# A change to a kernel

A Trainium2 kernel in raw Bass. Each change is traced through the code before it is run; then its result is given, and at the end why.

## The inputs

From the reference program:

~~~python
D_MODEL = 1024
BATCH = 1
SEQ = 256
DEPTH = 2
CHUNK = 64
N_A_LAYERS = DEPTH // 2
N_B_LAYERS = DEPTH - N_A_LAYERS
HEAD_DIM = 64
SB_HEADS = D_MODEL // HEAD_DIM
SB_BLOCK = 128
SW_Q_HEADS = D_MODEL // HEAD_DIM
SW_KV_HEADS = max(1, SW_Q_HEADS // 8)
SW_WINDOW = 128
SW_WINDOW_CHUNKS = SW_WINDOW // CHUNK
ROPE_THETA = 10000.0
N_GROUPS = 4
EXPERTS_PER_GROUP = 8
TOP_K_IN_GROUP = 2
EXPERT_FF = D_MODEL // 2
RMS_EPS = 1e-6
NEG_INF = -1e30
kernel_name = "yoco_stickbreak_swa_sink_hmoe"
_drawn_inputs = setup_inputs
def setup_inputs(seed: int = 0) -> dict:
    key = jax.random.key(seed)
    ks = jax.random.split(key, 20)
    f32 = jnp.float32
    D, NA, NB, L = D_MODEL, N_A_LAYERS, N_B_LAYERS, DEPTH
    G, Eg, F = N_GROUPS, EXPERTS_PER_GROUP, EXPERT_FF
    def nrm(k, shape, scale):
        return jax.random.normal(k, shape, f32) * scale
    def gain(k, shape):
        return 1.0 + 0.02 * jax.random.normal(k, shape, f32)
    sb_w = SB_HEADS * HEAD_DIM
    q_w = SW_Q_HEADS * HEAD_DIM
    kv_w = 2 * SW_KV_HEADS * HEAD_DIM
    return {
        "x": jax.random.normal(ks[0], (BATCH, SEQ, D), f32),
        "a_norm": gain(ks[1], (NA, D)),
        "a_w_qkv": nrm(ks[2], (NA, D, 3 * sb_w), D ** -0.5),
        "a_w_o": nrm(ks[3], (NA, sb_w, D), sb_w ** -0.5),
        "kv_norm": gain(ks[4], (D,)),
        "kv_w": nrm(ks[5], (D, kv_w), D ** -0.5),
        "b_norm": gain(ks[6], (NB, D)),
        "b_w_q": nrm(ks[7], (NB, D, q_w), D ** -0.5),
        "b_sinks": nrm(ks[8], (NB, SW_Q_HEADS), 0.5),
        "b_w_o": nrm(ks[9], (NB, q_w, D), q_w ** -0.5),
        "ffn_norm": gain(ks[10], (L, D)),
        "moe_w_group": nrm(ks[11], (L, D, G), D ** -0.5),
        "moe_b_group": nrm(ks[12], (L, G), 0.01),
        "moe_w_router": nrm(ks[13], (L, D, G, Eg), D ** -0.5),
        "moe_b_router": nrm(ks[14], (L, G, Eg), 0.01),
        "moe_w_gate": nrm(ks[15], (L, G, Eg, D, F), D ** -0.5),
        "moe_w_up": nrm(ks[16], (L, G, Eg, D, F), D ** -0.5),
        "moe_w_down": nrm(ks[17], (L, G, Eg, F, D), F ** -0.5),
        "final_norm": gain(ks[18], (D,)),
    }
def setup_inputs(seed=0):
    import zlib
    import numpy as np
    out = dict(_drawn_inputs(seed))
    spreads = {}
    factors = {'kv_norm': 3.284,
     'b_norm': 7.267,
     'b_sinks': 8.0,
     'moe_b_router': 3.561,
     'final_norm': 2.909}
    for name, (base, spread) in spreads.items():
        noise = np.random.default_rng([zlib.crc32(name.encode()), seed]).standard_normal(out[name].shape)
        drawn = base * np.exp(spread * noise) if base else spread * noise
        out[name] = __import__('jax').numpy.asarray(drawn.astype(out[name].dtype))
    for name, factor in factors.items():
        out[name] = (out[name] * factor).astype(out[name].dtype)
    return out
~~~

## The kernel

This version passes the check below. Parts that the changes do not touch are left out, as marked.

~~~python
from contextlib import ExitStack
import numpy as np
import concourse.bass as bass
from concourse import mybir
F32 = mybir.dt.float32
BF16 = mybir.dt.bfloat16
I32 = mybir.dt.int32
U32 = mybir.dt.uint32
ALU = mybir.AluOpType
ACT = mybir.ActivationFunctionType
AX = mybir.AxisListType
P = 128
SEQ, D = 256, 1024
T = SEQ // P
KD = D // P
DH = 64
HEADS = D // DH
PAIRS = HEADS // 2
KVH = 2
CHUNK = 64
NCH = SEQ // CHUNK
NG, NE = 4, 8
EXP = NG * NE
NPAD = 8
NLOG = NPAD + EXP
FF = D // 2
CAP = 32
QUAD = P // CAP
RING = 12
SLOT = 4096
NQ = EXP // QUAD
SLOTS_QUAD = 3 * QUAD
N_A, N_B = 8, 5
WARM_START = 4
# ... lines 35 to 40 stand in the diff
N_GAIN = 5
A_ID = 0
A_GAIN = A_ID + P
A_REST = A_GAIN + N_GAIN * KD
# ... lines 45 to 51 stand in the diff
A_ROPE = A_TRI + N_TRI
C_COS, C_SIN, C_SINK = 0, T * DH, 2 * T * DH
N_ROPE = C_SINK + PAIRS
N_SMALL = A_ROPE + N_ROPE
# ... lines 56 to 59 left out
def bc(ap, axis, n):
    shape = list(ap.shape)
    assert shape[axis] == 1
    shape[axis] = n
    return ap.broadcast_to(shape)
def in_slots(w, cols):
    w = np.asarray(w)[..., cols]
    k = w.shape[-2] // P
    return np.moveaxis(w.reshape(w.shape[:-2] + (k, P, w.shape[-1])), -3, -2)
def attention_slots(qkv, o):
    slots = [in_slots(qkv, slice(2 * D + 512 * i, 2 * D + 512 * (i + 1))) for i in range(2)]
    for i in range(4):
        cols = np.r_[256 * i:256 * (i + 1), D + 256 * i:D + 256 * (i + 1)]
        slots.append(in_slots(qkv, cols))
    slots += [in_slots(o, slice(512 * i, 512 * (i + 1))) for i in range(2)]
    return np.stack([a.reshape(P, SLOT) for a in slots])
def window_slots(kv, q, o):
    first = np.zeros((P, SLOT), np.float32)
    first[:, 0:KD * 256] = in_slots(kv, slice(0, 256)).reshape(P, -1)
    slots = [first]
    for w in (q, o):
        slots += [in_slots(w, slice(512 * i, 512 * (i + 1))).reshape(P, SLOT) for i in range(2)]
    return np.stack(slots)
def expert_slots(gate, up, down):
    both = np.stack([in_slots(gate, slice(None)), in_slots(up, slice(None))], 3)
    both = both.reshape(NG, NE, P, 2, 2, KD // 2, FF).transpose(0, 1, 4, 2, 3, 5, 6)
    last = in_slots(down, slice(None)).reshape(NG, NE, 1, P, SLOT)
    both = both.reshape(NG, NE, 2, P, SLOT)
    return np.concatenate([both, last], 2).reshape(3 * EXP, P, SLOT)
def small_parameters(a_norm, ffn_norm, kv_norm, b_norm, w_group, w_router, b_group, b_router, sinks):
    a = np.zeros((P, N_SMALL), np.float32)
    shape_constants(a)
    for i, g in enumerate((a_norm[0], ffn_norm[0], kv_norm, b_norm[0], ffn_norm[1])):
        a[:, A_GAIN + KD * i:A_GAIN + KD * (i + 1)] = np.asarray(g).reshape(KD, P).T
    for l in range(2):
        r = np.zeros((P, KD, NLOG), np.float32)
        r[:, :, 0:NG] = in_slots(w_group[l], slice(None))
        r[:, :, NPAD:] = in_slots(np.asarray(w_router[l]).reshape(D, EXP), slice(None))
        a[:, A_ROUTER + KD * NLOG * l:A_ROUTER + KD * NLOG * (l + 1)] = r.reshape(P, KD * NLOG)
        b = a[:, A_BIAS + NLOG * l:A_BIAS + NLOG * (l + 1)]
        b[:, NG:NPAD] = -3.0e38
        b[:, 0:NG] = b_group[l]
        b[:, NPAD:] = np.asarray(b_router[l]).reshape(EXP)
    for i in range(2):
        a[DH * i:DH * (i + 1), A_ROPE + C_SINK:N_SMALL] = np.asarray(sinks[0])[i::2]
    return a
def shape_constants(a):
    row, col = np.arange(P)[:, None], np.arange(P)[None, :]
# ... lines 108 to 113 stand in the diff
        ang = (np.arange(P) + P * t).astype(np.float32)[:, None] * inv[None, :].astype(np.float32)
        cos, sin = np.cos(ang), np.sin(ang)
        a[:, A_ROPE + C_COS + DH * t:A_ROPE + C_COS + DH * (t + 1)] = np.concatenate([cos, cos], 1)
        a[:, A_ROPE + C_SIN + DH * t:A_ROPE + C_SIN + DH * (t + 1)] = np.concatenate([-sin, sin], 1)
    a[:, A_IOTA:A_IOTA + CAP] = np.arange(CAP)
    a[:, A_THR:A_THR + N_THR] = CAP * (1 + np.arange(N_THR))
def build(nc, x, x_t, small_in, w_a, w_moe0, w_b, w_moe1, final_norm, out):
    w_moe = (w_moe0, w_moe1)
    ctx = ExitStack()
    with ctx:
        def sb(name, shape, dt=F32):
            return ctx.enter_context(nc.sbuf_tensor(name, shape, dt))
        def sem(name):
            return ctx.enter_context(nc.semaphore(name))
        ring = sb("ring", [P, RING, SLOT])
        h = sb("h", [P, T, D])
        xT = sb("xT", [P, KD, SEQ])
        oT = sb("oT", [P, KD, SEQ])
        par = sb("par", [P, N_FIXED])
        sil = sb("sil", [P, 2, P])
        hT = sb("hT", [P, 2, P])
        counting = sb("counting", [P, 2, P], BF16)
# ... lines 136 to 142 stand in the diff
        expo = sb("expo", [P, 1])
        one = sb("one", [P, 1])
# ... lines 145 to 151 stand in the diff
        xg = xT[:, 0:KD // 2, :].rearrange("p k n -> p (k n)").rearrange("p (k n) -> p k n", k=KD)
        def cutter(flat, size):
            at = [0]
            def cut(n):
# ... lines 156 to 161 left out
        qT = cut(2 * SEQ).rearrange("p (b q) -> p b q", b=2)
        kT = cut(2 * SEQ).rearrange("p (b k) -> p b k", b=2)
# ... lines 164 to 175 left out
        kdup = cut(KVH * SEQ).rearrange("p (h k) -> p h k", h=KVH)
# ... lines 177 to 186 left out
        pT = xT[:, :, :].rearrange("p k n -> p (k n)").rearrange(
            "p (b m n) -> p b m n", b=2, m=PAIRS)
        flat_o = oT[:, :, :].rearrange("p k n -> p (k n)")
        cut = cutter(flat_o, KD * SEQ)
# ... lines 191 to 210 stand in the diff
        acc = ps[:, 0:4, :].rearrange("p c (t n) -> p t c n", t=T)
# ... lines 212 to 217 stand in the diff
        diag_done = sem("diag_done")
        rstd_row = sem("rstd_row")
        normed = sem("normed")
        landed = [sem(f"landed{i}") for i in range(RING)]
# ... lines 222 to 231 left out
        var_done = sem("var_done")
        rstd_done = sem("rstd_done")
# ... lines 234 to 237 left out
        vchain = sem("vchain")
# ... lines 239 to 265 left out
        max_done = sem("max_done")
        p_exp = sem("p_exp")
        p_done = sem("p_done")
        pt_psum = sem("pt_psum")
# ... lines 270 to 275 stand in the diff
        member_done = sem("member_done")
        rank_psum = sem("rank_psum")
        routed = sem("routed")
        selg_done = sem("selg_done")
        sel_done = sem("sel_done")
# ... lines 281 to 284 left out
        xg_done = sem("xg_done")
# ... lines 286 to 293 left out
        summed = sem("summed")
# ... lines 295 to 304 left out
        def wait_a(eng, i):
            eng.wait_ge(landed[A_AT[i]], 16)
        def wait_b(eng, i, its):
            b = B_AT[i]
            eng.wait_ge(landed[b], its * (16 * PER[0][b]) + 16 * (IN_A[b] + 1))
        def wait_m(eng, layer, s, its, lit):
            b = MOE_AT[layer][s]
            here = 16 * (IN_A[b] + layer * IN_B[b] + MOE_AT[layer][0:s].count(b) + 1)
            if layer == 0:
                eng.wait_ge(landed[b], lit * (16 * PER[0][b]) + here)
            else:
                eng.wait_ge(landed[b], its * (16 * PER[0][b]) + lit * (16 * PER[1][b]) + here)
        def quarters(rows, t, half):
            return rows[:, t, D // 2 * half:D // 2 * (half + 1)].rearrange("p (c n) -> p c n", c=2)
        def xt_bank(n, t):
            return 2 * t + (4 if n == 2 else 0)
        def rows_stand(eng, n, t):
            if n == 0:
                eng.wait_ge(x_in[t], 16)
            elif n % 2:
                eng.wait_ge(h_done, 4 * (n // 2) + 2 * (t + 1))
            else:
# ... lines 327 to 333 stand in the diff
                    quad(g, eng.snap(lit + before), lit)
# ... lines 335 to 340 stand in the diff
                eng.reg_mov(bound, n)
            return n
        @block.sync
        def _(sp_):
# ... lines 345 to 351 left out
            sp_.dma_start(par[:, 0:A_REST], small_in[:, 0:A_REST]).then_inc(const_in, 16)
            flat_xt = xT[:, :, :].rearrange("p k n -> p (k n)")
            for i, (k0, k1) in enumerate(FIRST_BLOCKS):
                r = slice(SEQ * k0, SEQ * k1)
                sp_.dma_start(flat_xt[:, r], x_t[:, r]).then_inc(xt_in[i], 16)
                r = slice(512 * k0, 512 * k1)
# ... lines 358 to 362 left out
            sp_.dma_start(par[:, A_REST:N_FIXED], small_in[:, A_REST:N_FIXED]).then_inc(params_in, 16)
            for i in range(2, N_A):
                load(A_AT[i], w_a[i])
            def load_layer(layer, before):
                def load_quad(g, its, lit):
                    for s in range(SLOTS_QUAD):
                        src = w_moe[layer][bass.ds(g * SLOTS_QUAD + s, 1)].rearrange("a p n -> (a p) n")
                        load(MOE_AT[layer][s], src, its, layer * RING + s + 1)
                return passes(sp_, layer, before, load_quad)
            n1 = load_layer(0, 0)
            its = sp_.snap(n1 * NQ)
# ... lines 374 to 378 left out
            n2 = load_layer(1, its)
            sp_.wait_ge(freed, sp_.snap((n1 + n2) * NQ) * SLOTS_QUAD + RING + 1)
# ... lines 381 to 388 left out
        def _(pool):
# ... lines 390 to 394 left out
            nc.gpsimd.memset(qT[:, :, :], 0.0).then_inc(zeroed, 1)
# ... lines 396 to 408 left out
            def free_experts(layer, before):
                pool.wait_ge(counted, layer + 1)
                nc.gpsimd.tensor_copy(npass[:, layer:layer + 1], cnt[:, 1:2]).then_inc(routed, 1)
# ... lines 412 to 427 left out
            nc.gpsimd.tensor_scalar(counting[:, 1, :], nones, -1.0, None, ALU.mult).then_inc(prepared, 1)
# ... lines 429 to 434 left out
            n1 = free_experts(0, 0)
# ... lines 436 to 441 left out
            for i in range(4):
                t, half = i // 2, i % 2
                pool.wait_ge(rope_dve, i + 1)
                r = q_rows[:, t, 512 * half:512 * (half + 1)]
                nc.gpsimd.tensor_tensor(r, r, ropes[:, half, :], ALU.add).then_inc(rope_done, 1)
# ... lines 447 to 459 left out
        def _(act):
            after_attention = ps[:, 5:7, :].rearrange("p b n -> p (b n)")
            def square(n, t, its=None):
                rows = h[:, t, :]
                unread = (v_rows[:, t, :], after_attention, q_rows[:, t, :], after_attention,
                          flat_x[:, t, :])[n]
                if n == 4:
                    sums_stand(act, its)
                    rows = acc[:, t, :, :]
# ... lines 469 to 486 left out
            nc.scalar.memzero(idx8[:, 0, 0, 0:1]).then_inc(y_act, 1)
# ... lines 488 to 490 left out
            def store_qt(m):
# ... lines 492 to 494 left out
                nc.scalar.activation(qT[:, m % 2, :], ps[:, 0, 0:SEQ], ACT.Copy).then_inc(qt_stored, 1)
# ... lines 496 to 517 left out
            def moe(layer, before):
# ... lines 519 to 526 left out
                def quad(g, it, lit):
                    for k in range(KD):
                        act.wait_ge(xg_psum, it * KD + (k + 1))
                        nc.scalar.activation(xg[:, k, :], ps[:, B_XG[k % 2], 0:QUAD * CAP], ACT.Copy,
                                             scale=gain[:, gi, k:k + 1]).then_inc(xg_done, 1)
                    for e in range(QUAD):
                        b = e % 2
                        if e % 2:
                            act.wait_ge(selt_psum, it * (QUAD // 2) + (e // 2 + 1))
                            nc.scalar.activation(selT.rearrange("p x t n -> p (x t n)"), ps[:, B_SEL, :],
                                                 ACT.Copy).then_inc(selt_done, 1)
                        act.wait_ge(gu_psum, it * QUAD + (e + 1))
                        nc.scalar.activation(sil[:, b, :], ps[:, B_GU, 0:P], ACT.Silu
                                             ).then_inc(silu_done, 1)
                        act.wait_ge(ht_psum, it * QUAD + (e + 1))
                        nc.scalar.activation(hT[:, b, :], ps[:, B_HT, 0:P], ACT.Copy).then_inc(ht_done, 1)
                        act.wait_ge(y_psum, it * QUAD + (e + 1))
                        nc.scalar.activation(yq, ps[:, B_Y, 0:D // 4], ACT.Copy).then_inc(y_act, 1)
                return passes(act, layer, before, quad)
            n1 = moe(0, 0)
# ... lines 547 to 555 left out
            def store_q(i):
                act.wait_ge(qt_psum, i + 1)
                t, m0 = i // 2, 4 * (i % 2)
                nc.scalar.activation(qbd[0:DH, m0:m0 + 4, :, 0, :],
                                     ps[0:DH, i, :].rearrange("p (m c q) -> p m c q", m=4, c=2),
# ... lines 561 to 589 left out
            store_q(2)
            store_q(3)
            exp_scores(2)
            exp_scores(3)
            store_pT(2)
            store_pT(3)
            n2 = moe(1, its)
            for t in range(T):
                square(4, t, act.snap((n1 + n2) * NQ))
        @block.vector
        def _(dve):
            chain = [0]
            def link(ins):
                chain[0] += 1
                ins.then_inc(vchain, 1)
                dve.wait_ge(vchain, chain[0])
            def mark(ins):
                chain[0] += 1
                ins.then_inc(vchain, 1)
                return chain[0]
            V = nc.vector
            def store_transposed(n, gains):
                for t in range(T):
                    dve.wait_ge(xt_psum, T * (n - 1) + t + 1)
                    for gi, dst in gains:
                        src = ps[:, xt_bank(n, t) + 1, :].rearrange("p (k q) -> p k q", k=4)
                        d = dst[:, 4:8, P * t:P * (t + 1)]
                        if gi is None:
                            last = V.tensor_copy(d, src)
                        else:
                            last = V.tensor_tensor(d, src, bc(gain[:, gi, 4:8].unsqueeze(2), 2, P), ALU.mult)
                    last.then_inc(xt_dve, 1)
            V.memset(cnt[:, :], 0.0)
            dve.wait_ge(const_in, 16)
            for i, (k0, k1) in enumerate(FIRST_BLOCKS):
                dve.wait_ge(xt_in[i], 16)
                for k in range(k0, k1):
                    last = V.tensor_scalar(xTa[:, k, :], xT[:, k, :], gain[:, 0, k:k + 1], None, ALU.mult)
                last.then_inc(gained, 1)
            for t in range(T):
                dve.wait_ge(rstd_done, t + 1)
                V.tensor_scalar(diag[:, t, :], ident, ss[:, 2, t:t + 1], -1.0, ALU.mult, ALU.mult
                                ).then_inc(diag_done, 1)
            def store_v(i):
                t, half = i % 2, i // 2
                dve.wait_ge(v_psum, i + 1)
                V.tensor_scalar(v_rows[:, t, 512 * half:512 * (half + 1)], ps[:, 4 + i, :],
                                ss[:, 2, t:t + 1], None, ALU.mult).then_inc(v_done, 1)
# ... lines 638 to 648 left out
            for i in range(PAIRS + 3):
                if i < PAIRS:
# ... lines 651 to 653 left out
                    V.tensor_tensor(kT[:, i % 2, ::-1], ps[:, 1, 0:SEQ], bc(one[:, :], 1, SEQ), ALU.mult
                                    ).then_inc(kt_stored, 1)
                if 0 <= i - 1 < PAIRS:
                    m = i - 1
                    dve.wait_ge(leave_done, m + 1)
                    for a in range(2):
                        last = V.tensor_tensor_scan(leave[:, a, :], leave[:, a, :], first_key, 0.0,
                                                    ALU.mult, ALU.add)
                    link(last)
# ... lines 663 to 665 left out
                    for first, n in ((0, P), (P, SEQ)):
                        r = slice(first, first + n)
                        last = V.tensor_tensor(w_rows[:, :, r][:, :, ::-1], leave[:, :, r], take[:, :, r],
                                               ALU.mult)
                    last.then_inc(w_done, 1)
                if 0 <= i - 3 < PAIRS:
                    m = i - 3
                    dve.wait_ge(o_psum, m + 1)
                    V.tensor_copy(oT[:, m, :], ps[:, 6 + m % 2, 0:SEQ]).then_inc(o_done, 1)
            def add_attention(layer, i):
                r = slice(512 * (i % 2), 512 * (i % 2 + 1))
                dve.wait_ge(wo_psum, 4 * layer + i + 1)
                V.tensor_tensor(h[:, i // 2, r], h[:, i // 2, r], ps[:, WO_BANKS[layer][i], :], ALU.add
                                ).then_inc(h_done, 1)
            for i in range(4):
                add_attention(0, i)
# ... lines 682 to 687 stand in the diff
                for t in range(T):
                    last = V.scalar_tensor_tensor(out=logit[:, t, :], in0=lg[:, t, :],
                                                  scalar=ss[:, 2, t:t + 1], in1=rbias[:, layer, :],
                                                  op0=ALU.mult, op1=ALU.add)
                link(last)
                for t in range(T):
                    last = V.max(gtop8[:, t, :], logit[:, t, 0:NPAD])
                link(last)
                V.tensor_tensor(gexp[:, :, :], logit[:, :, 0:NG], spread(gtop8[:, :, 0:1], NG), ALU.subtract
                                ).then_inc(gsub_done, 1)
# ... lines 698 to 781 stand in the diff
                    last.then_inc(selw_done, 1)
                    V.tensor_scalar(rank[:, :, cols], rank[:, :, cols], float(-CAP), None, ALU.add)
                    for e in range(QUAD):
                        b = e % 2
# ... lines 786 to 792 stand in the diff
                sums_stand(dve, its)
                V.tensor_copy(quarters(h, t, 1), acc[:, t, 2:4, :]).then_inc(added[t], 1)
            store_transposed(2, [(2, xTkv), (3, xT)])
            def rope(dst, src, tmp, t, nh):
                hd = DH // 2
                for o, i, c0, c in ((dst, src, C_COS, slice(0, DH)),
                                    (tmp[:, :, 0:hd], src[:, :, hd:DH], C_SIN, slice(0, hd)),
                                    (tmp[:, :, hd:DH], src[:, :, 0:hd], C_SIN, slice(hd, DH))):
                    angles = angles_sinks[:, c0 + DH * t + c.start:c0 + DH * t + c.stop]
                    last = V.scalar_tensor_tensor(out=o, in0=i, scalar=ss[:, 2, t:t + 1],
                                                  in1=bc(angles.unsqueeze(1), 1, nh),
                                                  op0=ALU.mult, op1=ALU.mult)
                return last
            def rope_q(i):
# ... lines 807 to 809 left out
                t, half = i // 2, i % 2
                rope(*(a.rearrange("p (h d) -> p h d", h=8)
                       for a in (q_rows[:, t, 512 * half:512 * (half + 1)], ps[:, 6 + half, :],
                                 ropes[:, half, :])), t, 8).then_inc(rope_dve, 1)
            def store_q(i):
                dve.wait_ge(qt_psum, i + 1)
                t, m0 = i // 2, 4 * (i % 2)
                V.tensor_scalar(qbd[DH:P, m0:m0 + 4, :, 1, :],
                                ps[DH:P, i, :].rearrange("p (m c q) -> p m c q", m=4, c=2),
                                SCALE, None, ALU.mult).then_inc(qt_dve, 1)
# ... lines 820 to 832 left out
            def normalise(c):
# ... lines 834 to 838 left out
                V.tensor_tensor(pB[:, b, :, 0:w], pB[:, b, :, 0:w],
                                bc(sumB[:, b, :].unsqueeze(2), 2, w), ALU.mult).then_inc(p_done, 1)
# ... lines 841 to 888 left out
            for t in range(T):
# ... lines 890 to 892 left out
                for half in range(2):
                    gains = fgain[:, D // 2 * half:D // 2 * (half + 1)].rearrange("p (c n) -> p c n", c=2)
                    V.scalar_tensor_tensor(out=quarters(h, t, half), in0=acc[:, t, 2 * half:2 * half + 2, :],
                                           scalar=ss[:, 2, t:t + 1], in1=gains, op0=ALU.mult, op1=ALU.mult
                                           ).then_inc(out_done, 1)
        @block.tensor
        def _(pe):
            MM = nc.tensor.matmul
            def warm(bank, count):
                for _ in range(count):
                    MM(ps[:, bank, 2 * P:4 * P], ident, par[:, 0:2 * P], start=True, stop=True)
# ... lines 904 to 908 left out
                                                   h[:, t, P * k:P * (k + 1)], ident)
                    last.then_inc(xt_psum, 1)
            def xt_stands(n, t):
                pe.wait_ge(xt_act, T * (n - 1) + t + 1)
                pe.wait_ge(xt_dve, T * (n - 1) + t + 1)
            pe.wait_ge(zeroed, 1)
            for _ in range(WARM_START):
                MM(ps[:, 7, 0:SEQ], qT[:, 0, 0:P], qT[:, 0, :], start=True, stop=True)
            def project_v(half, k, t):
                wv = slot(A_AT[half]).rearrange("p (k n) -> p k n", k=KD)
                return MM(ps[:, 4 + 2 * half + t, :], xTa[:, k, P * t:P * (t + 1)], wv[:, k, :],
                          start=k == 0, stop=k == KD - 1)
            for i, (k0, k1) in enumerate(FIRST_BLOCKS):
                pe.wait_ge(gained, i + 1)
                if k1 == KD:
# ... lines 924 to 926 left out
                for k in range(k0, k1):
# ... lines 928 to 932 left out
            for t in range(T):
# ... lines 934 to 936 left out
                if t == 0:
                    pe.wait_ge(tri_in, 16)
                    pe.wait_ge(diag_done, T)
                    for u in range(T):
                        last = MM(ps[:, B_ROW, P * u:P * (u + 1)], nones, diag[:, u, :], start=True, stop=True)
                    last.then_inc(rstd_row, 1)
            def project_out(layer, i, its=None, m0=0, m1=KD):
                t, half = i // 2, i % 2
                if m0 == 0 and layer == 0:
                    wait_a(pe, 6 + half)
                elif m0 == 0:
                    wait_b(pe, 3 + half, its)
                w = slot(B_AT[3 + half] if layer else A_AT[6 + half]).rearrange("p (m n) -> p m n", m=KD)
                for m in range(m0, m1):
                    last = MM(ps[:, WO_BANKS[layer][i], :], oT[:, m, P * t:P * (t + 1)], w[:, m, :],
# ... lines 952 to 954 left out
            for i in range(PAIRS + 3):
                if i < PAIRS:
# ... lines 957 to 960 left out
                    for j, stored in enumerate((qt_stored, kt_stored)):
                        if m:
                            pe.wait_ge(stored, m)
                        for k in range(KD):
                            c0 = 256 * j + P * (m % 2)
# ... lines 966 to 974 left out
                if 0 <= i - 1 < PAIRS:
# ... lines 976 to 982 left out
                    for z, r in heads:
                        MM(z[:, 0:P], qT[r, b, 0:P], kT[r, b, P:SEQ], start=True, stop=True,
                           skip_group_check=True)
                    for z, r in heads:
                        last = MM(z[:, P:3 * P], qT[r, b, P:SEQ], kT[r, b, :], start=True, stop=True,
                                  skip_group_check=True)
# ... lines 989 to 1004 left out
                if 0 <= i - 3 < PAIRS:
# ... lines 1006 to 1010 left out
                    for kt in range(2):
                        for a in range(2):
                            hd = 2 * m + a
                            last = MM(ps[DH * a:DH * (a + 1), 6 + b, P * kt:SEQ],
                                      v_rows[:, kt, DH * hd:DH * (hd + 1)],
                                      wA[:, b, a, SEQ * kt:SEQ if kt == 0 else SEQ + P],
                                      start=kt == 0, stop=kt == 1, skip_group_check=True)
# ... lines 1018 to 1025 left out
            pe.wait_ge(o_done, PAIRS)
            for i, m0 in enumerate((6, 6, 6, 0)):
                project_out(0, i, None, m0)
            def moe(layer, before):
                transpose_rows(1 + 2 * layer)
# ... lines 1031 to 1052 stand in the diff
                    for t in range(T):
                        for c in range(4):
                            r = slice(CAP * c, CAP * (c + 1))
                            last = MM(acc[:, t, c, :], selT[r, e % 2, t, :], yq[r, :], start=False,
# ... lines 1057 to 1063 stand in the diff
                                pe.wait_ge(xg_done, it * KD + (k - 1))
                            for t in range(T):
                                last = MM(ps[:, B_XG[k % 2], 0:QUAD * CAP], h[:, t, P * k:P * (k + 1)],
                                          selg[:, t, :], start=t == 0, stop=t == T - 1)
                            last.then_inc(xg_psum, 1)
                    def gate_up(e, half):
                        s = 3 * e + half
# ... lines 1071 to 1078 stand in the diff
                                          w[:, :, k, P * j:P * (j + 1)],
                                          start=kk == 0, stop=kk == KD - 1, skip_group_check=True)
                        last.then_inc(gu_psum if half else gu_half, 1)
                    def keep_warm(e, i):
# ... lines 1083 to 1089 stand in the diff
                        pe.wait_ge(selw_done, it + 1)
                        for x in range(2):
                            for t in range(T):
                                at = P * (T * x + t)
                                for c in range(4):
                                    last = MM(ps[CAP * c:CAP * (c + 1), B_SEL, at:at + P],
# ... lines 1096 to 1102 stand in the diff
                            transpose_shares(e - 1)
                        if e:
                            keep_warm(e, 0)
                            gate_up(e, 0)
                            keep_warm(e, 1)
                        gate_up(e, 1)
                        if e:
                            combine(it, e - 1)
                        pe.wait_ge(hact_done, it * QUAD + (e + 1))
                        nc.tensor.transpose(ps[:, B_HT, 0:P], sil[:, b, :], ident).then_inc(ht_psum, 1)
                        pe.wait_ge(ht_done, it * QUAD + (e + 1))
                        pe.wait_ge(y_act, it * QUAD + (e + 1))
                        keep_warm(e, 2)
                        wait_m(pe, layer, 3 * e + 2, before, lit)
                        w = slot(MOE_AT[layer][3 * e + 2]).rearrange("p (j n) -> p j n", j=4)
                        for j in range(4):
                            for c in range(4):
                                last = MM(ps[CAP * c:CAP * (c + 1), B_Y, 0:256],
                                          hT[:, b, CAP * j:CAP * (j + 1)],
                                          w[:, j, 256 * c:256 * (c + 1)],
                                          start=j == 0, stop=j == 3, skip_group_check=True)
                        last.then_inc(y_psum, 1)
                    combine(it, QUAD - 1)
                return passes(pe, layer, before, quad)
            n1 = moe(0, 0)
            its = pe.snap(n1 * NQ)
            transpose_rows(2)
            def project_q(i, k0=0, k1=KD):
                t, half = i // 2, i % 2
                if k0 == 0:
                    wait_b(pe, 1 + half, its)
                if k0 == 0 and i >= 2:
# ... lines 1135 to 1151 left out
            def scores(c):
# ... lines 1153 to 1158 left out
                k0 = max(0, CHUNK * (c - 1))
# ... lines 1160 to 1200 left out
            for hk in range(KVH):
                for t in range(T):
                    c0 = SEQ * hk + P * t
# ... lines 1204 to 1261 left out
~~~

## The check

Each version is built for the chip and then run in the instruction-level simulator with its race detector on. The run must end, and the outputs must be finite and agree with the reference within bounds. A version can fail by a data race, a semaphore race, a deadlock, NaN or inf, wrong values, a read of memory that it has not written, or a refusal by the build. The simulator fills memory that was never written with NaN and refuses most reads of bytes that still belong to an earlier tile. The race detector takes semaphore waits and drains, with what follows from them, as order. Queue order serves between TensorE's matmuls and transposes, except in the row-tile case below; on another engine it does not order a compute instruction's write after an earlier compute instruction's read, whatever the distance. It also counts as data races, when nothing orders them, two engines on one PSUM bank and 32-partition quadrant, reads included; two matmuls from different row tiles of one tiling mode into one bank and quadrant; and two Pool instructions in which different Q7 cores both read or both write the same 16 partitions, the cores being counted from each operand's start partition. A wait on an engine's compute instruction covers its earlier compute instructions. Most reads of SBUF or PSUM bytes last written under another tensor's name are refused, padding included.

## Change 1, to the kernel above

~~~diff
--- before.py
+++ after.py
@@ -35,6 +35,7 @@
 FIRST_BLOCKS = ((0, 2), (2, 4), (4, 8))
 WARM_LAST = (3, 3, 3)
 EPS = 1e-6
+OTHER_GROUP = -1.0e30
 FAR = 10000.0
 SCALE = DH ** -0.5
 N_THR = SEQ // CAP - 1
@@ -45,7 +46,8 @@
 A_IOTA = A_REST
 A_THR = A_IOTA + CAP
 A_ROUTER = A_THR + 8
-A_BIAS = A_ROUTER + 2 * KD * NLOG
+A_FOLD = A_ROUTER + 2 * KD * NLOG
+A_BIAS = A_FOLD + NLOG
 N_FIXED = A_BIAS + 2 * NLOG
 A_TRI = N_FIXED
 N_TRI = 5 * P
@@ -108,6 +110,8 @@
     a[:, A_ID:A_ID + P] = row == col
     first = [(P - row == i).astype(np.float32) for i in (col, col, P + col)]
     a[:, A_TRI:A_TRI + N_TRI] = np.concatenate(first + [row < col, np.full((P, P), -1.0)], 1)
+    for i in range(2):
+        a[DH * i:DH * i + NLOG, A_FOLD:A_BIAS] = np.eye(NLOG)
     half = DH // 2
     inv = np.float32(10000.0) ** (-np.arange(half, dtype=np.float32) / np.float32(half))
     for t in range(T):
@@ -136,7 +140,7 @@
         member = sb("member", [P, T, EXP], BF16)
         idx8 = sb("idx8", [P, 2, T, 8], U32)
         tokw = sb("tokw", [P, T, EXP])
-        rank = sb("rank", [P, T, EXP])
+        rank = sb("rank", [P, T, EXP + QUAD])
         ss = sb("ss", [P, 3, T])
         npass = sb("npass", [P, 2], I32)
         cnt = sb("cnt", [P, 2])
@@ -145,7 +149,8 @@
         ps = ctx.enter_context(nc.psum_tensor("ps", [P, 8, 512], F32))
         ident = par[:, A_ID:A_ID + P]
         gain = par[:, A_GAIN:A_GAIN + N_GAIN * KD].rearrange("p (i k) -> p i k", i=N_GAIN)
-        wr = par[:, A_ROUTER:A_BIAS].rearrange("p (l k n) -> p l k n", l=2, k=KD)
+        fold = par[:, A_FOLD:A_BIAS]
+        wr = par[:, A_ROUTER:A_FOLD].rearrange("p (l k n) -> p l k n", l=2, k=KD)
         rbias = par[:, A_BIAS:N_FIXED].rearrange("p (l n) -> p l n", l=2)
         iota = par[:, A_IOTA:A_IOTA + CAP]
         xTkv = oT
@@ -191,20 +196,18 @@
         selg = cut(T * QUAD * CAP).rearrange("p (t n) -> p t n", t=T)
         selT = cut(2 * T * P).rearrange("p (x t n) -> p x t n", x=2, t=T)
         yq = cut(D // 4)
+        lgT = flat_o[:, T * QUAD * CAP:T * QUAD * CAP + T * P].rearrange("p (t n) -> p t n", t=T)
         tiny = cutter(flat_o[:, D:2 * D], D)
         logit = tiny(T * NLOG).rearrange("p (t n) -> p t n", t=T)
         gtop8 = tiny(T * 8).rearrange("p (t n) -> p t n", t=T)
         etop8 = tiny(T * 8).rearrange("p (t n) -> p t n", t=T)
-        esel = tiny(T * 8).rearrange("p (t n) -> p t n", t=T)
-        goh = tiny(T * NG).rearrange("p (t n) -> p t n", t=T)
+        gne = tiny(T * NG).rearrange("p (t n) -> p t n", t=T)
         gexp = tiny(T * NG).rearrange("p (t n) -> p t n", t=T)
         gsum = tiny(T)
-        oh = tiny(2 * T * NE).rearrange("p (r t n) -> p r t n", r=2, t=T)
-        prod = tiny(T * EXP).rearrange("p (t g e) -> p t g e", t=T, g=NG)
+        oh = tiny(2 * T * EXP).rearrange("p (r t n) -> p r t n", r=2, t=T)
+        among = tiny(T * EXP).rearrange("p (t n) -> p t n", t=T)
         e2 = tiny(T)
         w12 = tiny(2 * T).rearrange("p (r t) -> p r t", r=2)
-        wsum = tiny(T * NE).rearrange("p (t n) -> p t n", t=T)
-        msum = tiny(T * NE).rearrange("p (t n) -> p t n", t=T)
         thr = tiny(8)
         fgain = ring[:, MOE_AT[1][0], 0:D]
         flat_x = xT[:, :, :].rearrange("p k n -> p (k n)").rearrange("p (t n) -> p t n", t=T)
@@ -212,6 +215,7 @@
         B_ROW = 3
         B_GU, B_Y, B_HT, B_SEL = 4, 5, 6, 7
         B_XG = (B_SEL, B_Y)
+        B_LOGIT = (4, 7)
         first_in = [sem(f"first_in{i}") for i in range(len(FIRST_BLOCKS) - 1)]
         xt_in = [sem(f"xt_in{i}") for i in range(len(FIRST_BLOCKS))]
         gained = sem("gained")
@@ -270,6 +274,8 @@
         pt_done = sem("pt_done")
         ob_psum = sem("ob_psum")
         ob_done = sem("ob_done")
+        half_psum = sem("half_psum")
+        half_done = sem("half_done")
         lg_psum = sem("lg_psum")
         gsub_done = sem("gsub_done")
         gexp_done = sem("gexp_done")
@@ -327,7 +333,7 @@
                 eng.wait_ge(added[t], 2)
         def sums_stand(eng, its):
             eng.wait_ge(summed, its * QUAD)
-        def passes(eng, layer, before, quad):
+        def passes(eng, layer, before, quad, begin=None):
             def quads(r):
                 with nc.Fori(0, NQ, engines=[eng.engine], hint_back_edge=True) as g:
                     lit = eng.snap(r * NQ + g)
@@ -335,6 +341,8 @@
             bound = eng.alloc_register(f"bound{layer}")
             eng.reg_mov(bound, 1)
             with nc.Fori(0, bound, engines=[eng.engine]) as r:
+                if begin:
+                    begin()
                 quads(r)
                 eng.wait_ge(routed, layer + 1)
                 n = eng.value_load(npass[0:1, layer:layer + 1], min_val=1, max_val=SEQ // CAP)
@@ -682,6 +690,9 @@
             def spread(x3, n):
                 return bc(x3, 2, n)
             def route(layer):
+                for t in range(T):
+                    dve.wait_ge(half_psum, T * layer + t + 1)
+                    V.tensor_copy(lgT[:, t, :], ps[:, B_LOGIT[t], 0:P]).then_inc(half_done, 1)
                 dve.wait_ge(lg_psum, layer + 1)
                 lg = ps[:, 4, 0:T * 64].rearrange("p (t n) -> p t n", t=T)[:, :, 0:NLOG]
                 dve.wait_ge(rstd_done, T * (2 + 2 * layer))
@@ -698,84 +709,81 @@
                 for t in range(T):
                     last = V.max_index(idx8[:, 0, t, :], gtop8[:, t, :], logit[:, t, 0:NPAD])
                 link(last)
-                link(V.tensor_tensor(goh[:, :, :], bc(iota[:, 0:NG].unsqueeze(1), 1, T),
-                                     spread(idx8[:, 0, :, 0:1], NG), ALU.is_equal))
-                link(V.tensor_tensor(prod[:, :, :, :],
-                                     logit[:, :, NPAD:].rearrange("p t (g e) -> p t g e", g=NG),
-                                     bc(goh[:, :, :].unsqueeze(3), 3, NE), ALU.mult))
-                link(V.tensor_reduce(esel[:, :, :], prod.rearrange("p t g e -> p t e g"), AX.X, ALU.add))
-                for t in range(T):
-                    last = V.max(etop8[:, t, :], esel[:, t, :])
+                link(V.tensor_tensor(gne[:, :, :], bc(iota[:, 0:NG].unsqueeze(1), 1, T),
+                                     spread(idx8[:, 0, :, 0:1], NG), ALU.not_equal))
+                for t in range(T):
+                    last = V.scalar_tensor_tensor(out=among[:, t, :].rearrange("p (g e) -> p g e", g=NG),
+                                                  in0=bc(gne[:, t, :].unsqueeze(2), 2, NE),
+                                                  scalar=OTHER_GROUP,
+                                                  in1=logit[:, t, NPAD:].rearrange("p (g e) -> p g e", g=NG),
+                                                  op0=ALU.mult, op1=ALU.add)
+                link(last)
+                for t in range(T):
+                    last = V.max(etop8[:, t, :], among[:, t, :])
                 link(last)
                 V.tensor_tensor(e2.unsqueeze(2), etop8[:, :, 1:2], etop8[:, :, 0:1], ALU.subtract
                                 ).then_inc(gsub_done, 1)
                 for t in range(T):
-                    last = V.max_index(idx8[:, 1, t, :], etop8[:, t, :], esel[:, t, :])
-                found = mark(last)
+                    last = V.max_index(idx8[:, 1, t, :], etop8[:, t, :], among[:, t, :])
+                link(last)
+                for r in range(2):
+                    last = V.tensor_tensor(oh[:, r, :, :], bc(iota.unsqueeze(1), 1, T),
+                                           spread(idx8[:, 1, :, r:r + 1], EXP), ALU.is_equal)
+                link(last)
+                V.tensor_tensor(member[:, :, :], oh[:, 0, :, :], oh[:, 1, :, :], ALU.add
+                                ).then_inc(member_done, 1)
                 dve.wait_ge(gexp_done, 2 * layer + 1)
                 summed = mark(V.tensor_reduce(gsum, gexp[:, :, :], AX.X, ALU.add))
-                dve.wait_ge(vchain, found)
-                for r in range(2):
-                    last = V.tensor_tensor(oh[:, r, :, :], bc(iota[:, 0:NE].unsqueeze(1), 1, T),
-                                           spread(idx8[:, 1, :, r:r + 1], NE), ALU.is_equal)
-                chosen = mark(last)
+                dve.wait_ge(member_done, layer + 1)
+                base = mark(V.tensor_scalar(rank[:, :, 0:EXP], member[:, :, :], -FAR, FAR, ALU.mult, ALU.add))
+                dve.wait_ge(vchain, summed)
                 dve.wait_ge(gexp_done, 2 * layer + 2)
-                dve.wait_ge(vchain, summed)
                 product = mark(V.scalar_tensor_tensor(out=w12[:, 0, :], in0=e2, scalar=1.0, in1=gsum,
                                                       op0=ALU.add, op1=ALU.mult))
-                dve.wait_ge(vchain, chosen)
-                both_experts = mark(V.tensor_tensor(msum[:, :, :], oh[:, 0, :, :], oh[:, 1, :, :], ALU.add))
-                dve.wait_ge(vchain, product)
-                first_share = mark(V.reciprocal(w12[:, 0, :], w12[:, 0, :]))
-                def per_group(dst, x3):
-                    return V.tensor_tensor(dst.rearrange("p t (g e) -> p t g e", g=NG),
-                                           bc(goh[:, :, :].unsqueeze(3), 3, NE),
-                                           bc(x3.unsqueeze(2), 2, NG), ALU.mult)
-                dve.wait_ge(vchain, both_experts)
-                per_group(member[:, :, :], msum[:, :, :]).then_inc(member_done, 1)
-                dve.wait_ge(vchain, first_share)
+                dve.wait_ge(rank_psum, layer + 1)
+                dve.wait_ge(vchain, base)
+                link(V.tensor_tensor(rank[:, :, 0:EXP], rank[:, :, 0:EXP],
+                                     ps[:, 5, 0:T * EXP].rearrange("p (t n) -> p t n", t=T), ALU.add))
+            def share(layer):
+                link(V.reciprocal(w12[:, 0, :], w12[:, 0, :]))
                 shares = mark(V.tensor_tensor(w12[:, 1, :], w12[:, 0, :], e2, ALU.mult))
-                dve.wait_ge(member_done, layer + 1)
-                base = mark(V.tensor_scalar(rank[:, :, :], member[:, :, :], -FAR, FAR, ALU.mult, ALU.add))
+                fullest = mark(V.reduce_max(cnt[:, 0:1], ps[:, B_HT, 0:EXP], AX.X))
                 dve.wait_ge(vchain, shares)
                 for r in range(2):
                     last = V.tensor_tensor(oh[:, r, :, :], oh[:, r, :, :],
-                                           spread(w12[:, r, :].unsqueeze(2), NE), ALU.mult)
+                                           spread(w12[:, r, :].unsqueeze(2), EXP), ALU.mult)
                 weighted = mark(last)
-                dve.wait_ge(rank_psum, layer + 1)
-                dve.wait_ge(vchain, base)
-                mark(V.tensor_tensor(rank[:, :, :], rank[:, :, :],
-                                     ps[:, 5, 0:T * EXP].rearrange("p (t n) -> p t n", t=T), ALU.add))
-                dve.wait_ge(vchain, weighted)
-                weights = mark(V.tensor_tensor(wsum[:, :, :], oh[:, 0, :, :], oh[:, 1, :, :], ALU.add))
-                fullest = mark(V.reduce_max(cnt[:, 0:1], ps[:, 5, T * EXP:(T + 1) * EXP], AX.X))
-                dve.wait_ge(vchain, weights)
-                placed = mark(per_group(tokw[:, :, :], wsum[:, :, :]))
                 dve.wait_ge(vchain, fullest)
                 V.tensor_scalar(thr[:, 0:N_THR], par[:, A_THR:A_THR + N_THR], cnt[:, 0:1], 1.0,
                                 ALU.is_lt, ALU.add, accum_out=cnt[:, 1:2]).then_inc(counted, 1)
-                dve.wait_ge(vchain, placed)
+                dve.wait_ge(vchain, weighted)
+                link(V.tensor_tensor(tokw[:, :, :], oh[:, 0, :, :], oh[:, 1, :, :], ALU.add))
             def moe(layer, before):
                 store_transposed(1 + 2 * layer, [(None, xT)])
                 route(layer)
-                def quad(g, it, lit):
-                    cols = bass.ds(g * QUAD, QUAD)
-                    def by_expert(rows):
-                        return rows.rearrange("p (e s) -> p e s", e=QUAD)
-                    def chosen_rows():
-                        for t in range(T):
-                            last = V.tensor_tensor(by_expert(selg[:, t, :]), bc(iota.unsqueeze(1), 1, QUAD),
-                                                   bc(rank[:, t, cols].unsqueeze(2), 2, CAP), ALU.is_equal)
-                        return last
-                    chosen_rows().then_inc(sel_done, 1)
-                    dve.wait_ge(sel_done, it * 2 + 1)
+                def by_expert(rows):
+                    return rows.rearrange("p (e s) -> p e s", e=QUAD)
+                def chosen_rows(cols):
+                    for t in range(T):
+                        last = V.tensor_tensor(by_expert(selg[:, t, :]), bc(iota.unsqueeze(1), 1, QUAD),
+                                               bc(rank[:, t, cols].unsqueeze(2), 2, CAP), ALU.is_equal)
+                    return last
+                def select(cols, chosen):
+                    chosen_rows(cols).then_inc(sel_done, 1)
+                    dve.wait_ge(sel_done, chosen)
                     for t in range(T):
                         last = V.tensor_scalar(selg[:, t, :], selg[:, t, :], ss[:, 2, t:t + 1], None,
                                                ALU.mult)
                     last.then_inc(selg_done, 1)
+                select(slice(0, QUAD), 1 if layer == 0 else dve.snap(before * 2 + 2))
+                share(layer)
+                def begin():
+                    V.tensor_scalar(rank[:, :, EXP:EXP + QUAD], rank[:, :, 0:QUAD], float(-CAP), None, ALU.add)
+                def quad(g, it, lit):
+                    cols = bass.ds(g * QUAD, QUAD)
                     dve.wait_ge(xg_psum, it * KD + KD)
-                    chosen_rows().then_inc(sel_done, 1)
-                    dve.wait_ge(sel_done, it * 2 + 2)
+                    chosen_rows(cols).then_inc(sel_done, 1)
+                    dve.wait_ge(sel_done, it * 2 + (2 + layer))
                     for t in range(T):
                         last = V.tensor_tensor(by_expert(selg[:, t, :]), by_expert(selg[:, t, :]),
                                                bc(tokw[:, t, cols].unsqueeze(2), 2, CAP), ALU.mult)
@@ -786,7 +794,8 @@
                         dve.wait_ge(silu_done, it * QUAD + (e + 1))
                         V.tensor_tensor(sil[:, b, :], sil[:, b, :], ps[:, B_GU, P:2 * P], ALU.mult
                                         ).then_inc(hact_done, 1)
-                return passes(dve, layer, before, quad)
+                    select(bass.ds(g * QUAD + QUAD, QUAD), it * 2 + (3 + layer))
+                return passes(dve, layer, before, quad, begin)
             n1 = moe(0, 0)
             its = dve.snap(n1 * NQ)
             for t in range(T):
@@ -1031,22 +1040,32 @@
                 pe.wait_ge(prepared, 1)
                 for t in range(T):
                     xt_stands(1 + 2 * layer, t)
-                    for k in range(KD):
-                        last = MM(ps[:, 4, 64 * t:64 * t + NLOG], xT[:, k, P * t:P * (t + 1)],
-                                  wr[:, layer, k, :], start=k == 0, stop=k == KD - 1)
-                last.then_inc(lg_psum, 1)
-                def start_sums(t):
-                    for c in range(4):
+                    for i in range(KD // 2):
+                        for u in range(2):
+                            k0 = A_ROUTER + (KD * layer + 2 * i + u) * NLOG
+                            last = MM(ps[DH * u:DH * (u + 1), B_LOGIT[t], 0:P], par[:, k0:k0 + DH],
+                                      xT[:, 2 * i + u, P * t:P * (t + 1)], start=i == 0,
+                                      stop=i == KD // 2 - 1, skip_group_check=True)
+                    last.then_inc(half_psum, 1)
+                def start_sums(t, c0, c1):
+                    for c in range(c0, c1):
                         MM(acc[:, t, c, :], ident, h[:, t, D // 4 * c:D // 4 * (c + 1)], start=t == 0,
                            stop=False, skip_group_check=True)
-                start_sums(0)
+                pe.wait_ge(half_done, T * (layer + 1))
+                for t in range(T):
+                    last = MM(ps[:, 4, 64 * t:64 * t + NLOG], lgT[:, t, :], fold, start=True, stop=True,
+                              skip_group_check=True)
+                last.then_inc(lg_psum, 1)
+                start_sums(0, 0, 4)
+                start_sums(1, 0, 2)
                 pe.wait_ge(member_done, layer + 1)
                 for t in range(T + 1):
                     for u in range(min(t + 1, T)):
-                        last = MM(ps[:, 5, EXP * t:EXP * (t + 1)], counting[:, 0 if u == t else 1, :],
+                        dst = ps[:, 5, EXP * t:EXP * (t + 1)] if t < T else ps[:, B_HT, 0:EXP]
+                        last = MM(dst, counting[:, 0 if u == t else 1, :],
                                   member[:, u, :], start=u == 0, stop=u == min(t, T - 1))
                 last.then_inc(rank_psum, 1)
-                start_sums(1)
+                start_sums(1, 2, 4)
                 def combine(it, e):
                     pe.wait_ge(selt_done, it * (QUAD // 2) + (e // 2 + 1))
                     pe.wait_ge(y_act, it * QUAD + (e + 2))
@@ -1057,7 +1076,7 @@
                                       stop=False, skip_group_check=True)
                     last.then_inc(summed, 1)
                 def quad(g, it, lit):
-                    pe.wait_ge(selg_done, it + 1)
+                    pe.wait_ge(selg_done, it + (1 + layer))
                     def gather(ks):
                         for k in ks:
                             if k >= 2:
@@ -1071,8 +1090,10 @@
                         wait_m(pe, layer, s, before, lit)
                         w = slot(MOE_AT[layer][s]).rearrange("p (u k f) -> p u k f", u=2, k=4)
                         for k in range(4):
+                            kk = 4 * half + k
+                            if e == 0:
+                                pe.wait_ge(xg_done, it * KD + (kk + 1))
                             for j in range(4):
-                                kk = 4 * half + k
                                 last = MM(ps[CAP * j:CAP * (j + 1), B_GU, 0:2 * P].rearrange(
                                               "p (u f) -> p u f", u=2),
                                           xg[:, kk, CAP * e:CAP * (e + 1)],
@@ -1083,7 +1104,6 @@
                         if e == QUAD - 1:
                             warm(B_HT, WARM_LAST[i])
                     gather(range(KD // 2))
-                    pe.wait_ge(xg_done, it * KD + KD // 2)
                     gate_up(0, 0)
                     gather(range(KD // 2, KD))
                     def transpose_shares(e0):
@@ -1096,7 +1116,6 @@
                                               selg[:, t, CAP * (e0 + x):CAP * (e0 + x + 1)], ident,
                                               start=True, stop=True, skip_group_check=True)
                         last.then_inc(selt_psum, 1)
-                    pe.wait_ge(xg_done, it * KD + KD)
                     for e in range(QUAD):
                         b = e % 2
                         if e % 2:
~~~

### Trace

1. The diff in order.
   - Constants: adds `OTHER_GROUP`, and `A_FOLD` (40 columns) between router and bias.
   - `shape_constants`: writes two 40×40 identities, at rows 0 and 64.
   - `rank`: gains four columns.
   - Views: `lgT` at `flat_o[256:512]`, and a new tiny layout.
   - `B_LOGIT = (4, 7)`; new semaphores `half_psum` and `half_done`.
   - `passes`: gets `begin`.
   - DVE `route`, `share`, `select`: routing over 32 masked experts. The first selection comes before the loop, and each quad ends by selecting the next.
   - PE: logits in two 64-row halves, then folded. `start_sums` is split, the member count moves to bank 6, the `selg_done` values shift, and the `xg_done` waits move into `gate_up`.

2. Space. Per partition: ring 196608, h/xT/oT 24576, par 968×4 = 3872, sil and hT 2048, counting 512, member 128, idx8 128, tokw 256, rank 288, ss 24, npass 8, cnt 8, expo and one 8. The sum is 228464 bytes. Rounding the small tensors up to 32 bytes adds about 112. Physical SBUF is 229376. The sum was 228272 before, so the growth is 192 bytes, which fits.

3. Tiny buffers. 80+16+16+8+8+2+128+64+2+4+8 = 336 of 1024. `iota` has 32 columns, equal to `EXP`, so the one-hot shapes match.

4. Half logits. `par[:, k0:k0 + DH]` takes 64 columns where a block has 40. The last block (layer 1, k = 7) starts at `A_ROUTER+600` and ends at +664, which is 24 columns into `fold`. These bytes come from the same `par[:, A_REST:N_FIXED]` DMA. Output rows 40..63 and 104..127 are finite surplus, and `fold` is zero there. Each half starts its own quadrants with `start=i == 0`, so neither clears the other's bits. Even and odd k are summed by the two identities.

5. Are banks 4 and 7 free? PE waits `xt_stands` for that t. `xt_dve` follows all `add_attention` calls on DVE. The ACT square's scratch for n = 1 and 3 is banks 5 and 6. While DVE copies bank 4 for t = 0, PE writes bank 7. Rewriting bank 4 with the fold waits `half_done >= T * (layer + 1)`: 2, then 4. These accesses are ordered.

6. `lgT` overlaps `selT`. PE reads `lgT` before `transpose_shares`, and ACT writes `selT` only after `selt_psum`. DVE's write of `lgT` follows `half_psum`, a PE instruction later than the `project_out` reads of `oT`. Closed in both directions.

7. Masking. `gne` is 1 for another group, giving about -1e30. The chosen group's eight logits are therefore the top eight, and the first two indices are distinct. In `share`, `w12` is read after `select` waited on `sel_done`, which covers the earlier `product` on DVE. The share arithmetic is unchanged.

8. Bank 6 holds the counts. DVE's `reduce_max` of `ps[:, B_HT, 0:EXP]` comes after `selg_done`. Could PE write bank 6 meanwhile? In quad 0, gathers use banks 7 and 5 and gate/up uses bank 4. The transpose into `B_HT` waits `hact_done`, which DVE posts after `share`. `keep_warm` touches it only for e = 3. Bank 5's ranks were read under `link` before `select`. No collision.

9. Counts. Layer 0: the pre-select gives `sel_done` 1; quad 0 waits 2 and then 3; quad 1 waits 4 and 5. After b quads it is 2b+1. The layer 1 pre-select waits 2b+2, then 2b+3 and 2b+4. `selg_done` is it+1 in layer 0 and it+2 in layer 1. All match.

10. Wrap columns. `begin` puts `rank[0:4] - 32` into columns 32..35, and at g = 3 `select` reads `bass.ds(16, 4)`.

11. Step 10's index is wrong: g = 3 gives 3×4+4 = 16 only if `NQ` were 4, whereas `NQ = EXP // QUAD` = 8. The last g is 7 and reads columns 32..35, as `begin` intends; a middle trip g = 3 reads 16..19. The subtraction from `rank[0:4]` in quad 0 comes after `sel_done` waits that cover `begin`'s read. The next pass then sees equal values.

12. `selg` reuse inside a quad. The end-of-quad `select` overwrites `selg` while PE may still transpose it? The last `transpose_shares(2)` precedes `gate_up(3, …)`. ACT's Silu waits `gu_psum`, and DVE waits `silu_done` at it×4+4 before `select`, so PE's reads are finished.

13. `gate_up` waits. For e = 0 half 0, kk = 0..3 wait `xg_done` 1..4, whose gathers are already issued. Half 1 waits 5..8 after the gathers of 4..7. There is no cycle, and banks 5 and 7 are drained before reuse.

14. What does the extra selection after the last quad touch? It reads `rank`, `iota` and `ss[:, 2, t:t + 1]`, and writes `selg` in `oT`. After layer 0, `oT` is rewritten as `xTkv` only after PE's transposes, which wait `added[t] >= 2`. DVE's own increment there follows the selection. The n = 2 norm takes its rows behind the same values, though its wait is unprinted.

15. After layer 1, `square(4, t, …)` runs `sums_stand(act, its)`, that is `summed >= its*QUAD`. PE posts this after the last `combine`. Which DVE instruction does it cover? PE's last wait on DVE is `hact_done` at it×4+4, posted before `select(bass.ds(g * QUAD + QUAD, QUAD), …)`. The selection's `sel_done` is waited only by DVE, and its final `selg_done` has no printed waiter. So the final read of `ss[:, 2, t]` has no printed order against the final norm.

16. Who writes `ss[:, 2, t]` for the final norm? The output step multiplies by it, so it is rewritten. For n = 0, DVE's code from `V.memset(cnt…)` to `diag` is printed almost whole and only waits `rstd_done`, so the writer there is another engine. The n = 4 writer's lines are left out, as are lines 890 to 892. On the printed chain (`summed`, ACT square, rstd) nothing passes through DVE's last selection. Formerly the quad's last read of `ss` was at its beginning, which `hact_done` covered. The Trainium skill's architecture page says engines run in parallel and meet only through semaphores, so elapsed time gives no order.

17. Weighing. Logits, ranks, counts, banks and the wrap all close. One access stays open: DVE's surplus scaling after the last quad of layer 1 reads `ss[:, 2, :]` while another engine may write the final rstd. It would fall on every schedule, unless an unseen line makes the norm wait on DVE. The numbers would probably still be right. The forecast is a data race on `ss`.

Verdict before the run: it fails with a data race (chance of passing: 35 in 100).

### Result

The version failed with a data race.

~~~text
RaceCondition: Single-core race (core 0)
WRITE(ss) without proper synchronization with prior op READ(ss) which is DVE instruction #431, but this WRITE is only synchronized with DVE instructions through #428.
Prior Instruction I-1723 : DVE TensorScalarPtr wait:S[sel_done]>=R[DVE_tmp_1720] out=[dt.float32@oT_set:[[2048, 128], [1, 128]]] in=[dt.float32@oT_set:[[2048, 128], [1, 128]], dt.float32@ss_set+4:[[6, 128], [1, 1]]] op0=AluOpType.mult reverse0=False op1=AluOpType.bypass reverse1=False apply_transpose=False is_tensor_scalar_addr=False is_scalar_tensor_tensor=False is_tensor_tensor_scan=False negate_second_output=False 
Current Instruction I-667 :  PL TensorTensor wait:S[var_done]>=9 out=[dt.float32@ss_set+4:[[6, 128], [1, 1]]] in=[dt.float32@ss_set+2:[[6, 128], [1, 1]], dt.float32@expo_set:[[1, 128], [1, 1]]] op=AluOpType.pow  update:S[rstd_done]++1
~~~

## Trying a fix

Step 15 found it: DVE #431 is the last selection's t = 0 scaling, reading `ss[:, 2, 0]`; coverage stops at #428, the last `hact_done` product. Step 16's unnamed writer is Pool's pow behind `var_done` 9. The norm must first await the final `selg_done`, `its + 2`.

~~~diff
--- before.py
+++ after.py
@@ -474,4 +474,5 @@
                 if n == 4:
                     sums_stand(act, its)
+                    act.wait_ge(selg_done, its + 2)
                     rows = acc[:, t, :, :]
                     unread = unread.rearrange("p (c n) -> p c n", c=4)
~~~

Two pre-selections and one selection per quad make `its + 2` the exact final `selg_done`, so the wait neither stalls for ever nor precedes a later increment. DVE posts it without needing ACT's square, so no cycle forms. Pool's write likely follows that square through `var_done`, for both t. The risks are this unprinted link and a wrong value that the race hid; both look small. Chance of passing: 88 in 100.

The patched version passed the check.

The run confirms that the added wait orders DVE's last reads of `ss` before Pool's write, likely through `var_done`, for both t; the patched version was not run on a chip. The patch cures the fault and keeps the whole change. It gives up the overlap of the final squares with the surplus selection. "The norm must first await" is too strong for the square: only Pool's `pow` rewrites the column, so a wait in Pool's code would also do.

## Why change 1 failed

A write to bytes that another engine read earlier needs waits that lead back, directly or through other engines, to a post of that read or of a later instruction of its engine. The message puts the read at DVE #431 and the coverage of Pool's write at #428, so no such wait was there. Before the change each quad's scaling by `ss` preceded its own `hact_done` posts, so `summed` covered it.

On a chip the order is missing too, but the code shows that this last `selg` is never used again. An early overwrite would only spoil dead data, so only the checker objects (not run).

The trace in hindsight. The forecast before the first run was right, by the true cause, and steps 15 and 16 decided it. Step 11 is false in "gives 3×4+4 = 16 only if `NQ` were 4": that index is 16 at g = 3 whatever `NQ` is. `NQ` is 8, and the last trip, g = 7, reads columns 32..35, as the step then says. Its opening, "Step 10's index is wrong", is false too: `bass.ds(16, 4)` is what g = 3 reads, and only taking that trip for the wrap was an error. The result settles the writer that step 16 left unseen: Pool, with no unseen wait on DVE's last selection. Steps 14 and 16 leaned on left-out norm lines. The patched version's pass bears the cause out.

To carry over. When work for the next trip is moved to the end of a loop body, look at the surplus copy after the last trip and check that whoever next overwrites its inputs is ordered after it, by waits that lead back to its own last post or to that of a later compute instruction of its engine, or by an explicit drain with what follows from it, even where its result is unused.
